# A change to a kernel

A Trainium2 kernel in raw Bass. Each change is traced through the code before it is run; then its result is given, and at the end why.

## The inputs

From the reference program:

~~~python
D_MODEL = 2048
BATCH = 1
SEQ = 256
DEPTH = 1
SGU_WIDTH = D_MODEL // 2
SGU_CHUNK = 128
SGU_GROUPS = 8
SGU_GROUP_DIM = SGU_WIDTH // SGU_GROUPS
HY_WIDTH = D_MODEL // 2
HY_ORDER = 2
HY_SHORT = 3
HY_EMB = 33
HY_BANDS = (HY_EMB - 1) // 2
HY_FILTER_HIDDEN = 64
HY_DIRS = 2
HY_DECAY_TARGET = 1e-2
HY_FAST_DECAY = 0.3
HY_SLOW_DECAY = 1.5
HY_FILTER_INIT_SCALE = 0.05
N_BRANCHES = 2
D_FF = 4 * D_MODEL
IN_WIDTH = 2 * SGU_WIDTH + (HY_ORDER + 1) * HY_WIDTH + N_BRANCHES * D_MODEL
N_MOD = 6
DEEPNORM_ALPHA = (2.0 * DEPTH) ** 0.25
DEEPNORM_BETA = (8.0 * DEPTH) ** -0.25
LN_EPS = 1e-5
DEPTH_2 = 2
PLE_DIM = 256
POOL_EXPAND = 2
E_POOL = POOL_EXPAND * D_MODEL
POOL_WINDOWS = (2, 4, 8, 16)
N_POOL_GROUPS = len(POOL_WINDOWS)
G_POOL = E_POOL // N_POOL_GROUPS
N_HEADS = D_MODEL // 128
Q_RANK = 512
KV_RANK = 512
NOPE_DIM = 128
ROPE_DIM = 64
V_DIM = 128
QK_DIM = NOPE_DIM + ROPE_DIM
E_MLA = N_HEADS * V_DIM
ROPE_THETA = 10000.0
Q_BLOCK = 128
NEG_INF = -1e30
def setup_inputs(seed=0):
    out = dict(first_inputs(seed))
    for name, value in second_inputs(seed + 1).items():
        if name != "x":
            out[name + "_2"] = value
    return out
def setup_inputs(seed=0):
    import zlib
    import numpy as np
    out = dict(_drawn_inputs(seed))
    spreads = {}
    factors = {'b_ada': 4.589,
     'b_in': 8.0,
     'sgu_ln_g': 8.0,
     'sgu_ln_b': 8.0,
     'sgu_b': 8.0,
     'hy_conv_b': 8.0,
     'hy_w1': 5.372,
     'hy_b1': 8.0,
     'hy_w2': 4.528,
     'hy_b2': 8.0,
     'hy_freq': 8.0,
     'hy_w3': 4.513,
     'b_o': 4.278,
     'b_m1': 8.0,
     'b_m2': 3.976,
     'post_norm_2': 2.74,
     'pool_scale_2': 3.306,
     'mla_q_norm_2': 5.577,
     'mla_kv_norm_2': 3.804,
     'ple_norm_2': 23.172}
    for name, (base, spread) in spreads.items():
        noise = np.random.default_rng([zlib.crc32(name.encode()), seed]).standard_normal(out[name].shape)
        drawn = base * np.exp(spread * noise) if base else spread * noise
        out[name] = __import__('jax').numpy.asarray(drawn.astype(out[name].dtype))
    for name, factor in factors.items():
        out[name] = (out[name] * factor).astype(out[name].dtype)
    return out
~~~

## The kernel

This version passes the check below. Parts that the changes do not touch are left out, as marked.

~~~python
from contextlib import ExitStack
import math
import numpy as np
import concourse.bass as bass
from concourse import mybir
from concourse.alu_op_type import AluOpType as ALU
F32 = mybir.dt.float32
F32R = mybir.dt.float32r
I32 = mybir.dt.int32
ACT = mybir.ActivationFunctionType
AX = mybir.AxisListType
ds = bass.ds
P = 128
S = 256
# ... lines 15 to 18 left out
CH = 512
UNIT = 2048
HALF = UNIT // 2
SLOTS = 4
# ... lines 23 to 38 left out
def tables():
# ... lines 40 to 52 left out
    for j, width in enumerate((2, 4, 8, 16)):
        for to in range(S):
            n = min(to + 1, width)
            pool[j, to - n + 1:to + 1, to] = 1.0 / n
            pool[j, to, to] -= 1.0
# ... lines 58 to 64 left out
STREAM = [
# ... lines 66 to 74 left out
class Stage:
    def __init__(self, kinds, first, rounds, chunks):
        self.first, self.rounds, self.chunks = first, rounds, chunks
        self.pattern = "".join(f + r for f, r in chunks)
        self.length = len(self.pattern)
        self.kinds = kinds
        self.size = UNIT
        self.columns = False
        assert rounds == 1 or self.length % SLOTS == 0
    def _line(self, of, i, at_least=False):
        values = [of(r) for r in range(self.rounds)]
        if isinstance(i, int):
            return values[i]
        slope = of(self.rounds - 1) - of(self.rounds - 2) if self.rounds > 1 else 0
        offset = max(v - slope * r for r, v in enumerate(values) if r)
        assert at_least or all(v == offset + slope * r for r, v in enumerate(values))
        return i * slope + offset
    def load(self, i, j):
        return self._line(lambda r: self.first + r * self.length + j, i)
    def before(self, kind, i, j):
        return self._line(lambda r: self.kinds[:self.first + r * self.length + j].count(kind), i)
    def slot(self, j):
        return (self.first + j) % SLOTS
    def landed(self, i, j):
        return self._line(lambda r: 16 * ((self.first + r * self.length + j) // SLOTS + 1), i)
    def freed(self, kind, i, j):
        return self._line(lambda r: self.kinds[:max(self.first + r * self.length + j - SLOTS + 1, 0)].count(kind),
                          i, at_least=True)
    def half(self, i, j):
        return self._line(lambda r: 2 * self.kinds[:self.first + r * self.length + j].count("w"), i)
    def half_slot(self, j, half):
        return (2 * self.kinds[:self.first + j].count("w") + half) % SLOTS
def stages():
    out, kinds = {}, "".join("".join(f + r for f, r in chunks) * n for _, n, chunks in STREAM)
    first = 0
    for name, rounds, chunks in STREAM:
        out[name] = Stage(kinds, first, rounds, chunks)
        first += rounds * out[name].length
    out["k_pe"].size = KT * ROPE
    for name in ("proj0", "proj1"):
        out[name].columns = True
    return out
def rounds(eng, stage, body, last=False):
    n = stage.rounds
# ... lines 119 to 125 left out
def block_kernel(nc, a, out):
    ctx = ExitStack()
    ST = stages()
    def sem(name):
        return ctx.enter_context(nc.semaphore(name))
    ctx.enter_context(nc.sbuf_tensor("slab", [P, 207 * KB // 4], F32))
    def at(name, kb, shape, dt=F32):
        return nc.alloc_sbuf_tensor_at(name, [P, *shape], dt, offset=16512 + int(kb * KB))
    raw = [at(f"raw{i}", 8 * i, [UNIT]) for i in range(SLOTS)]
    w_hi = [at(f"w_hi{i}", 32 + 4 * i, [HALF], F32R) for i in range(SLOTS)]
    w_lo = [at(f"w_lo{i}", 48 + 4 * i, [HALF], F32R) for i in range(SLOTS)]
# ... lines 137 to 182 left out
    pool_stage = [at("pool_stage0", 184, [2, CH]), at("pool_stage1", 198, [2, CH])]
    p_tm = at("p_tm", 184, [4, S])
    p_hi = at("p_hi", 176, [4, S], F32R)
    p_lo = at("p_lo", 180, [4, S], F32R)
    mix_out_tm = [at("mix_out_tm0", 80, [2, D]), at("mix_out_tm1", 120, [2, D])]
    post_g = [at("post_g0", 96, [D]), at("post_g1", 112, [D])]
    proj = [at("proj0", 112, [2, D]), at("proj1", 136, [2, D])]
    x2_hi = at("x2_hi", 128, [KT, S], F32R)
    x2_lo = at("x2_lo", 144, [KT, S], F32R)
    gate_sig_tm = [at(f"gate_sig_tm{i}", 160 + 4 * i, [2, CH]) for i in range(2)]
    q_tm = at("q_tm", 120, [2, HEADS, QK])
    kv_tm = at("kv_tm", 144, [2, HEADS, NOPE + VD])
    lat = at("lat", 144, [2, 2, CH])
    mla_gate_out = [at(f"mla_gate_out{i}", 168 + 4 * i, [2, CH]) for i in range(2)]
    rope_t = at("rope_t", 112, [4, HEADS, ROPE // 2])
    mla_sig = [at(f"mla_sig{i}", 112 + 4 * i, [2, CH]) for i in range(2)]
    lat_junk = at("lat_junk", 152, [4, CH])
    q_hi = at("q_hi", 152, [4, S], F32R)
    q_lo = at("q_lo", 156, [4, S], F32R)
    k_pe = at("k_pe", 198, [2, ROPE])
    k_peT = at("k_peT", 118, [S])
    qk_fm = [at(f"qk_fm{i}", 112 + 2 * i, [2, S]) for i in range(2)]
    q_peT = [at(f"q_peT{i}", 116 + i, [S]) for i in range(2)]
    score = [at(f"score{i}", 184 + 1.5 * i, [3, P]) for i in range(2)]
    probT = [at(f"probT{i}", 187 + 1.5 * i, [3, P]) for i in range(2)]
    prob = [at(f"prob{i}", 198.5 + 1.5 * i, [3, P]) for i in range(2)]
    g_tm = at("g_tm", 80, [2, D])
    mask = at("mask", 96, [3, P])
    y_fm = [at(f"y_fm{i}", 190 + 4 * i, [4, S]) for i in range(2)]
    sgu_raw = at("sgu_raw", 190, [8, P])
    rows_a = at("rows_a", 194, [P])
    rows_b = at("rows_b", 194.5, [P])
    rows_c = at("rows_c", 195, [P])
    rows_d = at("rows_d", 195.5, [P])
    bias_bc = [at(f"bias_bc{i}", 198 + 2 * i, [CH]) for i in range(2)]
    ident = at("ident", 202, [P])
    fm_a = at("fm_a", 202.5, [P])
    fm_b = at("fm_b", 203, [P])
    fm_c = at("fm_c", 189.5, [120])
    mod = at("mod", 203.5, [6, KT])
    cond = at("cond", 204, [KT])
    sig_c = at("sig_c", 204.0625, [KT])
    ones = at("ones", 204.125, [2])
    stats = at("stats", 204.25, [2, 4, 6])
    mv = at("mv", 204.5, [2, 2])
    rstd = at("rstd", 204.5625, [2, 2])
    warm = at("warm", 204.625, [2])
    ones_m = at("ones_m", 205, [P])
    pos_i = at("pos_i", 188, [P], I32)
    pos_f = at("pos_f", 188.5, [P])
    pos = at("pos", 205.625, [2])
    freq = at("freq", 189, [ROPE // 2])
    ang_n = at("ang_n", 189.25, [2, ROPE // 2])
    rope_cos = at("rope_cos", 205.75, [2, ROPE // 2])
    rope_sin = at("rope_sin", 206, [2, ROPE // 2])
    eps = at("eps", 204.59375, [2])
    out_ss = at("out_ss", 206.25, [2, 2, 4])
    h_ss = at("h_ss", 206.3125, [4, 2, 4])
    rms = at("rms", 206.4375, [6, 3, 2])
    fm_d = at("fm_d", 206.59375, [2 * KT])
    lat_ss = at("lat_ss", 206.875, [3, 4])
    sm_max = at("sm_max", 206.75, [4, 2])
    sm_sum = at("sm_sum", 206.78125, [4, 2])
    sm_inv = at("sm_inv", 206.8125, [4, 2])
    COL = dict(pool_scale=0, q_norm=32, kv_norm=36, sgu_b=40, c=48, ln1_g=64, ln1_b=80, b1=96, b2=97, freq=98, skip=100)
    CONV = dict(z=0, w=24, b=96)
    ps = ctx.enter_context(nc.psum_tensor("ps", [P, 8, CH], F32))
# ... lines 250 to 256 stand in the diff
    half_used = sem("half_used")
    ada_added = sem("ada_added")
    acc_zeroed = sem("acc_zeroed")
    acc_ready = [sem(f"acc_ready{i}") for i in range(2)]
    ada_summed = sem("ada_summed")
    mod_ready = sem("mod_ready")
    pair_empty = sem("pair_empty")
    fm_full = sem("fm_full")
    fm_empty = sem("fm_empty")
    fm_hi = sem("fm_hi")
    fm_lo = sem("fm_lo")
    vectors_in = sem("vectors_in")
    hidden_in = sem("hidden_in")
    matrices_in = sem("matrices_in")
    sgu_turned = sem("sgu_turned")
    x_loaded = sem("x_loaded")
    vectors_out = sem("vectors_out")
    sgu_wT_out = sem("sgu_wT_out")
    setup_tr = sem("setup_tr")
    rows_zeroed = sem("rows_zeroed")
    ones_set = sem("ones_set")
    c_sig = sem("c_sig")
    cond_ready = sem("cond_ready")
    hid_mm = sem("hid_mm")
    hid_red = sem("hid_red")
    hid_sin = sem("hid_sin")
    filt_mm = sem("filt_mm")
    filt_win = sem("filt_win")
    filt_sum = sem("filt_sum")
    spec_mm = sem("spec_mm")
    spec_copied = sem("spec_copied")
    spec_stored = [sem(f"spec_stored{i}") for i in range(2)]
    bias_full = [sem(f"bias_full{i}") for i in range(2)]
    gelu_done = sem("gelu_done")
    sgu_consts = sem("sgu_consts")
    v_step = sem("v_step")
    s_step = sem("s_step")
    g_step = sem("g_step")
    var_ready = sem("var_ready")
    std_ready = sem("std_ready")
    vn_ready = sem("vn_ready")
    sgu_mm = sem("sgu_mm")
    sgu_out = sem("sgu_out")
    z_fm_ready = sem("z_fm_ready")
    conv_done = sem("conv_done")
    tm_full = sem("tm_full")
    tm_ready = sem("tm_ready")
    spec_in = sem("spec_in")
    hy_f = sem("hy_f")
    hy_prod = sem("hy_prod")
    hy_i = sem("hy_i")
    hy_gated = sem("hy_gated")
    gate_sig = sem("gate_sig")
    gate_stored = [sem(f"gate_stored{i}") for i in range(2)]
    gate_loaded = [sem(f"gate_loaded{i}") for i in range(2)]
    mix_ready = sem("mix_ready")
    mix_turned = sem("mix_turned")
    x_again = sem("x_again")
    normed_ready = sem("normed_ready")
    bias_o_in = sem("bias_o_in")
    ln_in = [sem(f"ln_in{i}") for i in range(2)]
    prep_done = sem("prep_done")
    y_ready = sem("y_ready")
    g2_ready = sem("g2_ready")
    ff_ready = sem("ff_ready")
    ln2_in = sem("ln2_in")
# ... lines 323 to 335 left out
    lat_ready = sem("lat_ready")
    lat_sq = sem("lat_sq")
    mla_silu = sem("mla_silu")
    mla_gate_stored = [sem(f"mla_gate_stored{i}") for i in range(2)]
    g_loaded = sem("g_loaded")
    angles = sem("angles")
    sines = sem("sines")
    pos_ready = sem("pos_ready")
    mask_ready = sem("mask_ready")
    k_peT_ready = sem("k_peT_ready")
    qk_turned = sem("qk_turned")
    qk_out = sem("qk_out")
    qpe_out = sem("qpe_out")
    scored = sem("scored")
    score_ready = sem("score_ready")
    prob_ready = sem("prob_ready")
    prob_turned = sem("prob_turned")
    probT_out = sem("probT_out")
    k_peT_out = sem("k_peT_out")
    o_mm = sem("o_mm")
    o_ready = sem("o_ready")
    out_stored = sem("out_stored")
    MIXER, PROJ, GATE = ("pool_out", "w_out"), ("proj0", "proj1"), ("gate0", "gate1")
    M_LN = (26, 46)
    M_MIXER, M_PROJ, M_GATE = (74, 107), (78, 111), (82, 115)
    RES_H, RES_GATE = (4, 12), (8, 16)
    RMS_X2, RMS_OUT, RMS_H, RMS_H2 = 0, (1, 4), (2, 5), 3
    H_FM = (53, 67)
    DIRECT = dict(mixed=0, ln1=4, ln2=12, pooled=20, scaled=28, p=36, h=(37, 51), h2=41, q=45, kv=46, o=47)
    block = ctx.enter_context(nc.Block())
    N_VECTORS = 21
    ADA_COLS = [0, 1, 3, 2, 4, 5]
    ADA_ACC = [0, 1, 1, 0, 1, 0]
    ADA_NTH = [1, 1, 2, 2, 3, 3]
    IN_COLS = ([W1, W1 + CH, 0, CH] + [2 * W1 + W1 * part_n + CH * b for b in range(2) for part_n in range(3)] +
               [5 * W1 + CH * n for n in range(8)])
    def chunk_end(st, i, c):
        pattern = "".join(f + r for f, r in st.chunks[:c + 1])
        return st.half(i, pattern.rindex("w")) + 2
    def end(st):
        return chunk_end(st, st.rounds - 1, len(st.chunks) - 1)
    def wait_apart(eng, semaphore, value):
        if not isinstance(value, int):
            eng.wait_ge(ones_set, 4)
        eng.wait_ge(semaphore, value)
    WIDE = ("w_o", "m2", "pool_out", "w_out", "gate1")
    def raw_half(st, j, half):
        n = st.size // 2
        if st.columns:
            return raw[st.slot(j)][:].rearrange("p (k c n) -> p c k n", k=2, c=2)[:, half]
        return raw[st.slot(j)][:, half * n:(half + 1) * n]
    def by_ktile(st, part):
        return part.rearrange("p (k n) -> p k n", k=2) if st.columns else part
    def pair_bank(m, t):
        return ps[:, 2 * (m % 2) + t, :]
    def cols(c):
        return slice(c * CH, (c + 1) * CH)
    def wait_chunk(eng, st, c, t):
        if c < 3:
            eng.wait_ge(half_used, chunk_end(st, c if st.rounds > 1 else 0, c if st.rounds == 1 else 0))
        elif t == 0:
            eng.wait_ge(first_done, 1 + [ST[name] for name in WIDE].index(st))
        else:
            eng.wait_ge(half_used, end(st))
    @block.sync
    def _(sync):
        def load(st, i, j, src):
# ... lines 403 to 419 stand in the diff
        def ada(n, block_n):
            col = ADA_COLS[block_n] * D
            return w_ada[:, ds(n, 1), col:col + D]
        def load_bias(n, col):
            slot = n % 2
            if n >= 2:
                sync.wait_ge(pair_empty, min(n - 1, 3) if n <= 11 else n - 1)
            sync.dma_start(bias_bc[slot][:], a["b_in"][0, col:col + CH].partition_broadcast(P)) \
                .then_inc(bias_full[slot], 16)
        st = ST["ada"]
        for i in range(8):
            for j in range(4):
                load(st, i, j, ada(4 * (i % 4) + j, i // 4))
        w_in = a["w_in"][0]
        chunk = 0
        kk = 0
        for name in ("in_vu", "in_h", "in_h2", "in_g"):
            st = ST[name]
            for i in range(st.rounds):
                w = 0
                for j, kind in enumerate(st.pattern):
                    if kind == "a":
                        load(st, i, j, ada(kk % 16, 2 + kk // 16))
                        kk += 1
                        continue
                    load(st, i, j, by_chunk(w_in, w % 4, IN_COLS[chunk]))
                    if w % 4 == 2 and name in ("in_vu", "in_g"):
                        load_bias(chunk, IN_COLS[chunk])
                    w += 1
                    chunk += w % 4 == 0
        st = ST["mix"]
        w = b = 0
        for j, kind in enumerate(st.pattern):
            if kind == "a":
                load(st, 0, j, ada(b, 4))
                b += 1
            else:
                src = a["w_branch_a"][0] if w % 4 < 2 else a["w_branch_b"][0]
                load(st, 0, j, by_chunk(src, w % 2, w // 4 * CH))
                w += 1
        st = ST["w_o"]
        w = 0
        for j, kind in enumerate(st.pattern):
            if kind == "a":
                load(st, 0, j, ada(b, 4))
                b += 1
            else:
                load(st, 0, j, by_chunk(a["w_o"][0], w % 4, w // 4 * CH))
                w += 1
        w_m1 = a["w_m1"][0]
        def m1(name, before, with_ada):
            st = ST[name]
            def body(i):
                w = b = 0
                for j, kind in enumerate(st.pattern):
                    if kind == "a":
                        load(st, i, j, ada(i * 4 + b, 5))
                        b += 1
                    else:
                        load(st, i, j, by_chunk(w_m1, w % 4, i * (2 * CH) + (before + w // 4) * CH))
                        w += 1
            if with_ada:
                for i in range(st.rounds):
                    body(i)
            else:
                rounds(sync, st, body)
        m1("m1a", 0, True)
        m1("m1b", 8, False)
        def out_chunks(name, w):
            st = ST[name]
            for c in range(st.rounds):
                for j in range(st.length):
                    load(st, c, j, by_chunk(w, j, c * CH))
        out_chunks("m2", a["w_m2"][0])
        def chunks(st, w, col):
            per = KT // 4
            rounds(sync, st, lambda i: [load(st, i, j, by_chunk(w, j % per, i * (2 * CH) + (j // per) * CH + col))
                                        for j in range(st.length)])
        w_pool = a["pool_w_in_2"][0]
        chunks(ST["pool_u"], w_pool, 0)
        st = ST["pool_g"]
        w_group = a["pool_w_group_2"][0].rearrange("g (k p) n -> p g k n", p=P)
        def pool_round(i):
            j = 0
            for c in range(2):
                for q in range(2):
                    src = w_group[:, ds(i, 1), 4 * q:4 * q + 4, c * CH:(c + 1) * CH].rearrange("p g k n -> p (g k) n")
                    load(st, i, j, src)
# ... lines 508 to 511 left out
        rounds(sync, st, pool_round)
# ... lines 513 to 519 left out
        st = ST["mla_in"]
# ... lines 521 to 542 left out
    def _(pool):
# ... lines 544 to 577 left out
        for slot in range(2):
# ... lines 579 to 642 left out
    def _(pe):
        mm = nc.tensor.matmul
        def products(st, i, j, half, kt, hi, lo, banks, first, last, tiles=(0, 1)):
            slot = st.half_slot(j, half)
            pe.wait_ge(lo_split, st.half(i, j) + half + 1)
            for c in range(2):
                wh, wl = (w[slot][:, c * CH:(c + 1) * CH] for w in (w_hi, w_lo))
                k = kt + c if isinstance(kt, int) else kt[0]
                start, stop = (first and c == 0, last and c == 1) if isinstance(kt, int) else (first, last)
# ... lines 652 to 660 left out
            elif last and half == 1:
# ... lines 662 to 664 left out
        def chunk(st, i, c, m, m_static, hi, lo, kts=KT, middle=None):
            j = sum(len(f + r) for f, r in st.chunks[:c])
            if not isinstance(m, int) or m >= 2:
                pe.wait_ge(pair_empty, m - 1)
            kt = 0
            for kind in "".join(st.chunks[c]):
                if kind == "w":
# ... lines 672 to 677 left out
        def units(st, i, m, hi, lo, which, tiles=(0, 1), c=0, ready=None):
            base = sum(len(f + r) for f, r in st.chunks[:c])
            loads = [base + j for j, kind in enumerate("".join(st.chunks[c])) if kind == "w"]
            for u in which:
                if ready:
                    ready(u)
                for half in range(2):
                    k = 4 * (u % 4) if hi is x_hi else 4 * u
                    products(st, i, loads[u], half, k + 2 * half, hi, lo, pair(m % 2), u + half == 0,
                             u == len(loads) - 1 and half == 1, tiles)
        def split_units(st, i, m, hi, lo, which, c=0, ready=None):
# ... lines 689 to 691 left out
        def turned_chunk(st, m, g, turn_q, hi, lo, ahead=False):
# ... lines 693 to 712 left out
        def chunk_fm(st, i, c, m):
# ... lines 714 to 716 left out
            for kind in "".join(st.chunks[c]):
                if kind == "w":
                    for half in range(2):
                        slot = st.half_slot(j, half)
                        pe.wait_ge(lo_split, st.half(i, j) + half + 1)
                        for e in range(2):
                            k = kt + e
                            for ct in range(4):
                                wh, wl = (w[slot][:, e * CH + ct * P:e * CH + (ct + 1) * P] for w in (w_hi, w_lo))
                                to = ps[:, 2 * (m % 2) + ct // 2, ct % 2 * S:(ct % 2 + 1) * S]
                                mm(to, wl, x_hi[:, k, :], start=k == 0 and ct % 2 == 0, stop=False,
                                   skip_group_check=True)
                                mm(to, wh, x_hi[:, k, :], start=False, stop=False, skip_group_check=True)
                                ins = mm(to, wh, x_lo[:, k, :], start=False, stop=k == KT - 1,
# ... lines 731 to 734 left out
        def turn(g, src, q, slot=None):
            slot = g % 2 if slot is None else slot
            if not isinstance(g, int) or g >= 2:
                pe.wait_ge(fm_empty, g - 1)
            for k in range(4):
                for t in range(2):
                    ins = nc.tensor.transpose(fm_ps[slot][:, k, t * P:(t + 1) * P],
                                              src[:, t, (4 * q + k) * P:(4 * q + k + 1) * P], ident[:])
# ... lines 743 to 774 left out
        for it in range(4):
# ... lines 776 to 791 left out
            for m, src in ((0, h_sum), (1, h_bwd)):
                for f in range(2):
                    for t in range(2):
                        ins = mm(ps[:, 2 * m + f, :], dft[:, m, t, f * P:(f + 1) * P], src[:, t, :],
# ... lines 796 to 805 left out
        def first_chunk(st, groups, kts=KT):
# ... lines 807 to 811 left out
        FIRST = {st: [j for j, k in enumerate(st.pattern) if k == "w"][:4] for st in ST.values()}
        st = ST["in_vu"]
# ... lines 814 to 818 left out
        st = ST["in_h"]
# ... lines 820 to 828 left out
        st = ST["in_h2"]
# ... lines 830 to 861 left out
        def inverse(n):
            pe.wait_ge(hy_prod, n + 1)
            for ct in range(4):
                for m, part in enumerate((prod_re[:], spec[:, 2:4])):
                    for f in range(2):
                        ins = mm(ps[:, 4 + ct // 2, ct % 2 * S:(ct % 2 + 1) * S], part[:, f, ct * P:(ct + 1) * P],
                                 dft[:, 2 + m, f, :], start=m + f == 0, stop=m + f == 2)
            ins.then_inc(fm_full if n % 2 else hy_i, 1)
        st = ST["in_g"]
# ... lines 871 to 877 left out
        def yb(part):
            return lambda k: hy_r[k // 4][:, part, k % 4, :]
        st = ST["mix"]
# ... lines 881 to 896 left out
        st = ST["w_o"]
# ... lines 898 to 900 left out
        units(st, 0, 26, x_hi, x_lo, range(2), ready=mixed_turned)
        pe.wait_ge(mix_ready, 4)
        turn(11, mixed[1], 0)
        units(st, 0, 26, x_hi, x_lo, range(2, 4), ready=mixed_turned)
# ... lines 905 to 911 left out
        st = ST["m1a"]
# ... lines 913 to 916 left out
        def m1_round(st, before):
            def body(i):
                for c in range(2):
                    n = i * 2 + (before + c)
                    if isinstance(n, int) and n == 0:
# ... lines 922 to 924 left out
                    if not isinstance(n, int) or n > 0:
# ... lines 926 to 928 left out
        rounds(pe, st, m1_round(st, 0))
        rounds(pe, ST["m1b"], m1_round(ST["m1b"], 8))
        st = ST["m2"]
# ... lines 932 to 947 left out
        st = ST["pool_u"]
        pe.wait_ge(g2_ready, 1)
        turned_chunk(st, 50, 32, lambda q: turn_normed(32, q, 4), x_hi, x_lo)
        def pool_turn(g, n_group, c):
            pe.wait_ge(fm_empty, g - 1)
            slot = (g % 2) if isinstance(g, int) else c
# ... lines 954 to 990 left out
        st = ST["pool_out"]
# ... lines 992 to 1018 left out
        st = ST["mla_in"]
# ... lines 1020 to 1031 left out
        st = ST["k_pe"]
        pe.wait_ge(pair_empty, 91)
        for half in range(2):
            pe.wait_ge(lo_split, st.half(0, 0) + half + 1)
# ... lines 1036 to 1063 left out
                ins = nc.tensor.transpose(ps[0:ROPE, 2, t * P:(t + 1) * P], q_tm[:, t, h, NOPE:QK],
                                          ident[:])
            ins.then_inc(qk_turned, 1)
        def head_score(h):
            pe.wait_ge(qk_out, h + 1)
            pe.wait_ge(qpe_out, h + 1)
            if h >= 2:
                pe.wait_ge(score_ready, h - 1)
            qk, qp = qk_fm[h % 2], q_peT[h % 2]
            for t in range(2):
                keys = slice(0, (t + 1) * P)
                bank = ps[:, 3 + h % 2, t * P:(2 * t + 1) * P]
                mm(bank, qk[:, 0, t * P:(t + 1) * P], qk[:, 1, keys], start=True, stop=False)
                ins = mm(bank, qp[0:ROPE, t * P:(t + 1) * P], k_peT[0:ROPE, keys], start=False, stop=True)
            ins.then_inc(scored, 1)
        def head_prob(h):
            pe.wait_ge(prob_ready, 2 * (h + 1))
            if h >= 2:
                pe.wait_ge(probT_out, h - 1)
            for b in range(3):
                ins = nc.tensor.transpose(ps[:, 5 + h % 2, b * P:(b + 1) * P], prob[h % 2][:, b], ident[:])
            ins.then_inc(prob_turned, 1)
        def head_value(h):
            pe.wait_ge(probT_out, h + 1)
            if h >= 1:
                pe.wait_ge(o_ready, h)
            v = kv_tm[:, :, h, NOPE:NOPE + VD]
            pt = probT[h % 2]
            mm(ps[:, 7, 0:P], pt[:, 0], v[:, 0], start=True, stop=True)
            mm(ps[:, 7, P:2 * P], pt[:, 1], v[:, 0], start=True, stop=False)
            mm(ps[:, 7, P:2 * P], pt[:, 2], v[:, 1], start=False, stop=True).then_inc(o_mm, 1)
        pe.wait_ge(pair_empty, 107)
        pe.wait_ge(fm_empty, 63)
        for t in range(2):
            ins = nc.tensor.transpose(ps[0:ROPE, 7, t * P:(t + 1) * P], k_pe[:, t, :], ident[:])
        ins.then_inc(k_peT_ready, 1)
        for step in range(HEADS + 3):
            if step < HEADS:
                head_turn(step)
            if step == 0:
                pe.wait_ge(k_peT_out, 1)
            if 0 <= step - 1 < HEADS:
                head_score(step - 1)
            if 0 <= step - 2 < HEADS:
                head_prob(step - 2)
            if 0 <= step - 3 < HEADS:
                head_value(step - 3)
        pe.wait_ge(o_ready, HEADS)
        st = ST["w_out"]
        turned_chunk(st, 107, 63, lambda q: turn_heads(63 + q, q), x_hi, x_lo)
        for c in (1, 2, 3):
            pe.wait_ge(pair_empty, 107 + c - 1)
            (units if c < 3 else split_units)(st, c, 107 + c, x_hi, x_lo, range(4))
        projection(1)
        turned_chunk(ST["gate1"], 115, 67, lambda q: turn_h(1, q), x_hi, x_lo, True)
        for c in (1, 2, 3):
            pe.wait_ge(pair_empty, 115 + c - 1)
            (units if c < 3 else split_units)(ST["gate1"], c, 115 + c, x_hi, x_lo, range(4))
    @block.scalar
    def _(act):
        steps = [0]
        def then(ins):
            steps[0] += 1
            ins.then_inc(s_step, 1)
            act.wait_ge(s_step, steps[0])
        def round_unit(st, i, j):
            for half in range(2):
# ... lines 1131 to 1138 stand in the diff
            nc.scalar.copy(by_ktile(st, w_hi[st.half_slot(j, half)][:, 0:n]), raw_half(st, j, half)).then_inc(hi_split, 1)
        def run_at(st, i, hooks):
            n = 0
            for j, kind in enumerate(st.pattern):
                for half in range(2 if kind == "w" else 0):
                    if n in hooks:
                        hooks[n]()
                    round_half(st, i, j, half)
                    n += 1
            if n in hooks:
                hooks[n]()
        def run(st, i, hook, before=None, tail=None):
            j = 0
            if before and isinstance(i, int) and i == 0:
                before()
            for c, (front, rest) in enumerate(st.chunks):
                for n, kind in enumerate(front + rest):
                    if n == len(front):
                        hook(i, c)
                    if kind == "w":
                        round_unit(st, i, j)
                    j += 1
                if not rest:
                    hook(i, c)
                if tail:
                    tail(i, c)
        def no(i, c):
            pass
        def group(g, s, hi, read):
            group_read(g, s, read)
            group_round(g, s, hi)
        def group_read(g, s, read):
            y = y_fm[s % 2]
            act.wait_ge(fm_full, g + 1)
            if s >= 2:
                act.wait_ge(fm_lo, s - 1)
            ps_g = fm_ps[g % 2]
            if read is None:
                ins = nc.scalar.copy(y[:], ps_g)
            else:
                for k in range(4):
                    ins = read(k, y[:, k], ps_g[:, k])
            ins.then_inc(fm_empty, 1)
        def group_round(g, s, hi):
            act.wait_ge(fm_empty, g + 1)
            nc.scalar.copy(hi, y_fm[s % 2][:]).then_inc(fm_hi, 1)
        def direct(g, hi, scale=None, slot=None):
            act.wait_ge(fm_full, g + 1)
            bank = fm_ps[g % 2 if slot is None else slot]
            if scale is None:
                ins = nc.scalar.copy(hi, bank)
            else:
                for k in range(4):
                    ins = nc.scalar.activation(hi[:, k], bank[:, k], ACT.Copy, scale=scale[:, k:k + 1])
            ins.then_inc(direct_hi, 1)
        def direct_affine(g, q, scale, bias):
            act.wait_ge(fm_full, g + 1)
            for k in range(2):
                n = 4 * q + k
                ins = nc.scalar.activation(x_hi[:, n], fm_ps[g % 2][:, k], ACT.Identity, scale=scale[:, n:n + 1],
                                           bias=bias[:, n:n + 1])
            ins.then_inc(direct_hi, 1)
            act.wait_ge(y_ready, q + 1 if g < 16 else q + 5)
            nc.scalar.copy(x_hi[:, 4 * q + 2:4 * q + 4], y_fm[q % 2][:, 2:4]).then_inc(direct_hi, 1)
        def affine(scale, bias, q):
            def read(k, o, i):
                n = 4 * q + k
                if bias is None:
# ... lines 1207 to 1234 left out
        for dst, src in vectors:
            act.dma_start(dst, src).then_inc(vectors_in, 16)
        for n, (dst, src) in enumerate(matrices):
            act.dma_start(dst, src).then_inc(hidden_in if n < 4 else matrices_in, 16)
# ... lines 1239 to 1249 left out
        for it in range(4):
# ... lines 1251 to 1254 left out
            to = spec_out[slot][:].rearrange("p a n -> p (a n)")
            nc.scalar.copy(to, ps[:, 0:4, :].rearrange("p a n -> p (a n)")).then_inc(spec_copied, 1)
            act.wait_ge(spec_copied, it + 1)
            act.dma_start(spec_dram[it // 2, it % 2], to).then_inc(spec_stored[slot], 16)
# ... lines 1259 to 1266 left out
        def gelu(n):
            act.wait_ge(pair_empty, n + 1)
            part = vu[:, n // 2, :, (n % 2) * CH:(n % 2 + 1) * CH]
            nc.scalar.activation(part, part, ACT.Gelu).then_inc(gelu_done, 1)
        st = ST["in_vu"]
# ... lines 1272 to 1303 left out
        st = ST["in_h"]
# ... lines 1305 to 1332 left out
        st = ST["in_g"]
# ... lines 1334 to 1337 left out
        def mix_hook(_, c):
# ... lines 1339 to 1342 left out
            elif c == 3:
# ... lines 1344 to 1346 left out
            elif c % 2 == 0 and c >= 4:
# ... lines 1348 to 1356 left out
        def relu2(n, c):
            wait_apart(act, fm_full, n + 17)
            if isinstance(n, int) and n == 0:
# ... lines 1360 to 1374 left out
        def m1a_round(i):
            if isinstance(i, int) and i == 0:
# ... lines 1377 to 1380 left out
        rounds(act, ST["m1a"], m1a_round)
        rounds(act, ST["m1b"], lambda i: run(ST["m1b"], i, m1_hook(8)))
# ... lines 1383 to 1572 left out
            act.wait_ge(qk_turned, h + 1)
            if h >= 2:
                act.wait_ge(scored, h - 1)
            nc.scalar.copy(qk_fm[h % 2][:].rearrange("p a s -> p (a s)"), ps[:, h % 2, :]).then_inc(qk_out, 1)
        def head_exp(h):
            act.wait_ge(score_ready, h + 1)
            if h >= 2:
                act.wait_ge(prob_turned, h - 1)
            for t in range(2):
                blocks = slice(t, 2 * t + 1)
                nc.scalar.activation(prob[h % 2][:, blocks], score[h % 2][:, blocks], ACT.Exp,
                                     bias=sm_max[:, h % 4, t:t + 1], accum_out=sm_sum[:, h % 4, t:t + 1]) \
                    .then_inc(prob_ready, 1)
        def head_probT(h):
            act.wait_ge(prob_turned, h + 1)
            if h >= 2:
                act.wait_ge(o_mm, h - 1)
            nc.scalar.copy(probT[h % 2][:].rearrange("p b k -> p (b k)"), ps[:, 5 + h % 2, 0:3 * P]) \
                .then_inc(probT_out, 1)
        def o_operand(q):
            direct(63 + q, x_hi[:, 4 * q:4 * q + 4])
        def attention():
            act.wait_ge(pair_empty, 107)
            for step in range(HEADS + 2):
                if step < HEADS:
                    head_turned(step)
                if 0 <= step - 1 < HEADS:
                    head_exp(step - 1)
                if 0 <= step - 2 < HEADS:
                    head_probT(step - 2)
            for q in range(2):
                o_operand(q)
        run_at(ST["w_out"], 0, {4: attention, 6: lambda: o_operand(2), 8: lambda: o_operand(3)})
        for c in (1, 2, 3):
            run_at(ST["w_out"], c, {4: lambda: both_squares(1, c - 1)})
        mixer_end(1)
        for t in range(2):
            gate_sigmoid(1, 3, (t,))
    @block.vector
    def _(dve):
        steps = [0]
        tt, tsc, stt = nc.vector.tensor_tensor, nc.vector.tensor_scalar, nc.vector.scalar_tensor_tensor
        def then(ins):
            steps[0] += 1
            ins.then_inc(v_step, 1)
            dve.wait_ge(v_step, steps[0])
        def rest_unit(st, i, j):
            for half in range(2):
                rest_half(st, i, j, half)
        def rest_half(st, i, j, half):
            dve.wait_ge(hi_split, st.half(i, j) + half + 1)
            n = st.size // 2
            slot = st.half_slot(j, half)
            tt(by_ktile(st, w_lo[slot][:, 0:n]), raw_half(st, j, half),
               by_ktile(st, w_hi[slot][:, 0:n].bitcast(F32)), ALU.subtract).then_inc(lo_split, 1)
        def run_at(st, i, hooks, ada=None):
            n = n_a = 0
            for j, kind in enumerate(st.pattern):
                if kind == "a":
                    block_n, kk = ada(i, n_a)
                    add_ada(st, i, j, block_n, kk)
                    n_a += 1
                for half in range(2 if kind == "w" else 0):
                    if n in hooks:
                        hooks[n]()
                    rest_half(st, i, j, half)
                    n += 1
# ... lines 1640 to 1646 stand in the diff
            if not isinstance(done, int) or done > 0:
                dve.wait_ge(ada_added, done)
            buf = acc[ADA_ACC[block_n]]
            stt(out=buf[:], in0=raw[st.slot(j)][:], scalar=cond[:, ds(kk, 1)], in1=buf[:], op0=ALU.mult,
                op1=ALU.add).then_inc(ada_added, 1)
        def run(st, i, hook, ada=None, before=None, tail=None):
            j = n_a = 0
            if before and isinstance(i, int) and i == 0:
                before()
            for c, (front, rest) in enumerate(st.chunks):
                for n, kind in enumerate(front + rest):
                    if n == len(front):
                        hook(i, c)
                    if kind == "w":
                        rest_unit(st, i, j)
                    else:
                        block_n, kk = ada(i, n_a)
                        add_ada(st, i, j, block_n, kk)
                        n_a += 1
                    j += 1
                if not rest:
                    hook(i, c)
                if tail:
                    tail(i, c)
        def direct_rest(g, d, hi, lo, scale=None):
            dve.wait_ge(direct_hi, d + 1)
            bank = fm_ps[g % 2]
            if scale is None:
                ins = tt(lo, bank, hi.bitcast(F32), ALU.subtract)
            else:
                for k in range(4):
                    ins = stt(out=lo[:, k], in0=bank[:, k], scalar=scale[:, k:k + 1], in1=hi[:, k].bitcast(F32),
                              op0=ALU.mult, op1=ALU.subtract)
            ins.then_inc(fm_empty, 1)
        def group_rest(s, hi, lo):
            dve.wait_ge(fm_hi, s + 1)
            tt(lo, y_fm[s % 2][:], hi.bitcast(F32), ALU.subtract).then_inc(fm_lo, 1)
        dve.wait_ge(vectors_in, 16 * N_VECTORS)
        nc.vector.tensor_copy(pos_f[0:2, :], pos_i[0:2, :]).then_inc(pos_ready, 1)
        dve.wait_ge(setup_tr, 1)
        then(nc.vector.tensor_copy(pos[:], ps[:, 4, 2 * P:2 * P + 2]))
        nc.vector.tensor_copy(fm_a[:], ps[:, 4, 0:P])
        nc.vector.tensor_copy(fm_c[:], ps[:, 4, 3 * P:3 * P + 120])
        nc.vector.tensor_copy(fm_d[:], ps[:, 4, 264:296])
        nc.vector.tensor_copy(fm_b[:], ps[:, 4, P:2 * P]).then_inc(vectors_out, 1)
        dve.wait_ge(vectors_out, 1)
        dve.wait_ge(c_sig, 1)
        then(tt(cond[:], sig_c[:], fm_b[:, COL["c"]:COL["c"] + KT], ALU.mult))
        def sine_arg(buf, n, k):
            then(tsc(n, buf, INV_2PI, MAGIC, ALU.mult, ALU.add))
            then(tsc(n, n, MAGIC, None, ALU.subtract))
            for c in TWO_PI:
                then(stt(out=buf, in0=n, scalar=-c, in1=buf, op0=ALU.mult, op1=ALU.add))
            return tsc(buf, buf, SIN_MAX, -SIN_MAX, ALU.min, ALU.max)
        def hidden(layer):
            dve.wait_ge(hid_mm, layer + 1)
            bias = fm_b[0:HID, COL["b1"] + layer:COL["b1"] + layer + 1]
            freq = fm_b[0:HID, COL["freq"]:COL["freq"] + 1]
            then(tsc(hid_arg[0:HID, :], ps[0:HID, 0, 0:S], bias, freq, ALU.add, ALU.mult))
            sine_arg(hid_arg[0:HID, :], hid_n[0:HID, :], layer).then_inc(hid_red, 1)
        def filters(it):
            c = it % 2
            dve.wait_ge(filt_mm, it + 1)
            if it:
                dve.wait_ge(spec_mm, it)
            win = window[:, :, c * CH:(c + 1) * CH]
            tt(h_fwd[:], ps[:, 4:6, :], win, ALU.mult)
# ... lines 1714 to 1720 left out
        st = ST["ada"]
# ... lines 1722 to 1731 left out
        def out_of_pair(st, i, c, m, out_):
# ... lines 1733 to 1736 left out
            bias = bias_bc[m % 2][:].unsqueeze(1).to_broadcast([P, 2, CH])
# ... lines 1738 to 1748 left out
        def conv_sides(n):
            dve.wait_ge(z_fm_ready, n + 1)
            z, to = z_fm[n % 2], hy[n // 3]
            col = n % 3 * (W1 // P) + n // 3 * 4
            for tap in (0, 2):
                for ct in range(4):
                    o, i = to[:, n % 3, ct], z[:, ct]
# ... lines 1756 to 1765 left out
        st = ST["in_vu"]
        for i in range(2):
            run(st, i, in_vu, lambda i, n: (2, 4 * i + n))
        def moments(src, width, t):
            for n in range(width // CH):
                ins = nc.vector.bn_stats(stats[:, t, n, :], src[:, t, n * CH:(n + 1) * CH])
# ... lines 1772 to 1797 left out
        st = ST["in_h"]
# ... lines 1799 to 1845 left out
        def in_g(i, c):
# ... lines 1847 to 1855 left out
            elif n:
# ... lines 1857 to 1862 left out
        st = ST["in_g"]
        for i in range(4):
            run(st, i, in_g, lambda i, n: (3, 4 * i + n))
        st = ST["mix"]
# ... lines 1867 to 1879 left out
        def mix_hook(_, n):
# ... lines 1881 to 1887 left out
            elif i:
# ... lines 1889 to 1894 left out
        def wide(part):
            return part.unsqueeze(1).to_broadcast([P, 2, CH])
        def branch_add(which, st, c, tiles=(0, 1)):
            part = slice(tiles[0], tiles[-1] + 1)
# ... lines 1899 to 1901 left out
            ins = tt(tmp[:, part], ps[:, 2 * (m % 2):2 * (m % 2) + 2, :][:, part],
                     gate.unsqueeze(1).to_broadcast([P, len(tiles), CH]), ALU.mult)
# ... lines 1904 to 1908 left out
            then(tt(res[:, part, cols(c)], res[:, part, cols(c)], tmp[:, part], ALU.add))
# ... lines 1910 to 1940 left out
        def normalize(q):
            for t in range(2):
                part = res[:, t, cols(q)]
                ins = tsc(part, part, mv[:, t, 0:1], rstd[:, 1, t:t + 1], ALU.subtract, ALU.mult)
            ins.then_inc(normed_ready, 1)
        def affine_rest(g, q, d, scale, bias):
# ... lines 1947 to 1956 left out
            for k in (0, 2):
                dve.wait_ge(direct_hi, d + 2 * q + 1 + k // 2)
                part = slice(4 * q + k, 4 * q + k + 2)
                ins = tt(x_lo[:, part], y[:, k:k + 2], x_hi[:, part].bitcast(F32), ALU.subtract)
            ins.then_inc(fm_empty, 1)
        def copy_pair(st, i, c, slot, to, free=None):
            dve.wait_ge(half_used, chunk_end(st, i, c))
            if free is not None:
                dve.wait_ge(fm_full, free)
            nc.vector.tensor_copy(to, ps[:, 2 * slot:2 * slot + 2, :]).then_inc(pair_empty, 1)
        def m1_out(st, i, c, n):
            copy_pair(st, i, c, c, ff_stage[c][:], n + 15 if not isinstance(n, int) or n >= 2 else None)
        run(ST["w_o"], 0, w_o_hook, lambda i, n: (4, 8 + n), tail=w_o_tail)
        def m1_hook(st, base):
            def hook(i, c):
                if c:
                    m1_out(st, i, 0, i * 2 + base)
                elif not isinstance(i, int) or i:
                    m1_out(st, i - 1, 1, i * 2 + (base - 1))
                elif base:
# ... lines 1977 to 1997 left out
        def m1a_round(i):
            ada = lambda i, n: (5, i * 4 + n)
            if isinstance(i, int) and i == 0:
# ... lines 2001 to 2005 left out
        rounds(dve, ST["m1a"], m1a_round)
        rounds(dve, ST["m1b"], lambda i: run(ST["m1b"], i, m1_hook(ST["m1b"], 8)))
# ... lines 2008 to 2020 left out
        def ff_prepare(c):
# ... lines 2022 to 2025 left out
            part = res[:, :, cols(c)]
            then(tt(bias, bias, acc[0][:, cols(c)], ALU.mult))
            then(stt(out=shift, in0=shift, scalar=ALPHA, in1=bias, op0=ALU.mult, op1=ALU.add))
            then(stt(out=part, in0=part, scalar=ALPHA, in1=wide(gain), op0=ALU.mult, op1=ALU.mult))
            tt(part, part, wide(shift), ALU.add).then_inc(prep_done, 1)
# ... lines 2031 to 2071 left out
        def x2_out(c):
            if c == 0:
                dve.wait_ge(ln2_in, 32)
            for n in (c, c + 1):
                dve.wait_ge(fm_full, 33 + n)
                part = res[:, :, cols(n)]
                then(tt(part, part, wide(ln2_g[:, cols(n)]), ALU.mult))
                tt(part, part, wide(ln2_b[:, cols(n)]), ALU.add).then_inc(res_ready, 1)
        def sum_squares(k, src):
            nc.vector.reduce_sum(rms[:, k, 0], src, axis=AX.X).then_inc(rms_sum, 1)
# ... lines 2082 to 2102 left out
        def pool_product(i, c):
# ... lines 2104 to 2106 left out
            if not isinstance(n, int) or n >= 2:
# ... lines 2108 to 2161 left out
        def gate_add(layer, c, tiles=(0, 1)):
            dve.wait_ge(pair_empty, M_GATE[layer] + c + 1 + (tiles == (1,)))
            part = slice(tiles[0], tiles[-1] + 1)
            gated = gate_sig_tm[c % 2][:, part]
            then(tt(gated, gated, proj[layer][:, part, cols(c)], ALU.mult))
            tt(res[:, part, cols(c)], res[:, part, cols(c)], gated, ALU.add).then_inc(res_ready, 1)
# ... lines 2168 to 2247 left out
        def latent_out(st, n, m, to):
            copy_pair(st, 0, n, m % 2, to[:, :, n * CH:(n + 1) * CH])
# ... lines 2250 to 2255 left out
        def rotate_heads(t):
            x = q_tm[:, t, :, NOPE:QK]
            cos, sin = (tb[:, t].unsqueeze(1).to_broadcast([P, HEADS, ROPE // 2]) for tb in (rope_cos, rope_sin))
# ... lines 2259 to 2331 left out
def kernel(**inputs):
# ... lines 2333 to 2338 left out
    for name, value in {**inputs, **tables()}.items():
        v = _np.ascontiguousarray(value)
        arrays[f"in_{name}"] = v
        aps[name] = nc.dram_tensor(f"in_{name}", v.shape, _mybir.dt.from_np(v.dtype), kind="ExternalInput").ap()
    out = nc.dram_tensor("out", (1, S, D), _mybir.dt.float32, kind="ExternalOutput").ap()
    block_kernel(nc, aps, out)
    return _run(nc, [arrays], core_ids=[0]).results[0]["out"]
~~~

## The check

Each version is built for the chip and then run in the instruction-level simulator with its race detector on. The run must end, and the outputs must be finite and agree with the reference within bounds. A version can fail by a data race, a semaphore race, a deadlock, NaN or inf, wrong values, a read of memory that it has not written, or a refusal by the build. The simulator fills memory that was never written with NaN and refuses most reads of bytes that still belong to an earlier tile. The race detector takes semaphore waits and drains, with what follows from them, as order. Queue order serves between TensorE's matmuls and transposes, except in the row-tile case below; on another engine it does not order a compute instruction's write after an earlier compute instruction's read, whatever the distance. It also counts as data races, when nothing orders them, two engines on one PSUM bank and 32-partition quadrant, reads included; two matmuls from different row tiles of one tiling mode into one bank and quadrant; and two Pool instructions in which different Q7 cores both read or both write the same 16 partitions, the cores being counted from each operand's start partition. A wait on an engine's compute instruction covers its earlier compute instructions. Most reads of SBUF or PSUM bytes last written under another tensor's name are refused, padding included.

## Change 1, to the kernel above

~~~diff
--- before.py
+++ after.py
@@ -250,7 +250,7 @@
     fm_ps = [ps[:, 4 + 2 * g:6 + 2 * g, :].rearrange("p a (b s) -> p (a b) s", s=S) for g in range(2)]
     spec_dram = nc.dram_tensor("spec_dram", [2, 2, P, 4 * CH], F32).ap()
     gate_dram = nc.dram_tensor("gate_dram", [S, 2 * D], F32).ap()
-    raw_full = [sem(f"raw_full{i}") for i in range(SLOTS)]
+    raw_full = [[sem(f"raw_full{i}_{half}") for half in range(2)] for i in range(SLOTS)]
     hi_split = sem("hi_split")
     lo_split = sem("lo_split")
     first_done = sem("first_done")
@@ -403,17 +403,30 @@
             slot = st.slot(j)
             kind = st.pattern[j]
             used_w, used_a = st.freed("w", i, j) * 2, st.freed("a", i, j)
-            if not isinstance(used_w, int) or used_w > 0:
-                wait_apart(sync, lo_split, used_w)
+            early = True
+            if isinstance(i, int):
+                before = st.first + i * st.length + j - SLOTS
+                early = before >= 0 and st.kinds[before] == "w" and not st.columns and st.size == UNIT
+                for other in ST.values():
+                    if other.first <= before < other.first + other.rounds * other.length:
+                        early = early and not other.columns and other.size == UNIT
             if not isinstance(used_a, int) or used_a > 0:
                 wait_apart(sync, ada_added, used_a)
-            size = 1
-            for n in src.shape[1:]:
-                size *= n
-            dst = raw[slot][:, 0:size]
-            if len(src.shape) == 3:
-                dst = dst.rearrange("p (k n) -> p k n", k=src.shape[1])
-            sync.dma_start(dst, src).then_inc(raw_full[slot], 16)
+            for half in range(2):
+                used = used_w - 1 if early and half == 0 else used_w
+                if not isinstance(used, int) or used > 0:
+                    wait_apart(sync, lo_split, used)
+                if st.columns:
+                    to = raw[slot][:].rearrange("p (k c n) -> p c k n", k=2, c=2)[:, half]
+                    part = src[:, :, half * CH:(half + 1) * CH]
+                elif kind == "a":
+                    to = raw[slot][:, half * HALF:(half + 1) * HALF].unsqueeze(1)
+                    part = src[:, :, half * HALF:(half + 1) * HALF]
+                else:
+                    k, n = src.shape[1] // 2, st.size // 2
+                    to = raw[slot][:, half * n:(half + 1) * n].rearrange("p (k n) -> p k n", k=k)
+                    part = src[:, half * k:(half + 1) * k]
+                sync.dma_start(to, part).then_inc(raw_full[slot][half], 16)
         def by_chunk(w, q, col, kts=4, width=CH):
             return w.rearrange("(k p) n -> p k n", p=P)[:, kts * q:kts * (q + 1), ds(col, width)]
         w_ada = a["w_ada"][0].rearrange("(k p) n -> p k n", p=P)
@@ -1131,8 +1144,7 @@
                 round_half(st, i, j, half)
         def round_half(st, i, j, half):
             h = st.half(i, j) + half
-            if half == 0:
-                act.wait_ge(raw_full[st.slot(j)], st.landed(i, j))
+            act.wait_ge(raw_full[st.slot(j)][half], st.landed(i, j))
             if not isinstance(h, int) or h >= SLOTS:
                 act.wait_ge(half_used, h - (SLOTS - 1))
             n = st.size // 2
@@ -1640,7 +1652,8 @@
             if n in hooks:
                 hooks[n]()
         def add_ada(st, i, j, block_n, kk):
-            dve.wait_ge(raw_full[st.slot(j)], st.landed(i, j))
+            for half in range(2):
+                dve.wait_ge(raw_full[st.slot(j)][half], st.landed(i, j))
             done = st.before("a", i, j)
             if isinstance(done, int) and done % 16 == 0:
                 dve.wait_ge(acc_ready[ADA_ACC[block_n]], 16 * ADA_NTH[block_n])
~~~

### Trace

1. Hunks in order.
- `raw_full` goes from 4 semaphores to 4×2, one per slot and half.
- `load` on the sync queue: one DMA into `raw[slot]` becomes two. The `ada_added` wait moves first. The `lo_split` wait is made per half, with `used_w - 1` for half 0 when `early`. The destination and source views are new.
- `round_half` (ScalarE) waits `raw_full[slot][half]` for each half.
- `add_ada` (VectorE) waits both halves.

2. Semaphores. Four are added. The printed `sem(...)` names plus the 13 hidden lines come to well under 200, against the 256 on the core, of which some are reserved. Values are unchanged: every load puts exactly 16 on each half semaphore, and `landed` = 16*(index//4+1). Load 0 gives 16 on slot 0, load 4 gives 32, and load 31 (slot 3) gives 16*8 = 128. Every branch of `load` reaches `then_inc(raw_full[slot][half], 16)` for both halves, `a`, columns and `k_pe` included, so neither count can lag.

3. Shapes, kind `a`. `w_ada[:, ds(n, 1), col:col + D]` is [128,1,2048]. `part` is [128,1,1024], and `to` is 1024 elements with `unsqueeze(1)`, also [128,1,1024]. The two halves cover 0..2047, all that `add_ada` reads.

4. Shapes, kind `w`. `by_chunk` gives [128,4,512], so k=2, n=1024 and `to` is [128,2,512] at half*1024. `raw_half` reads `half * n:(half + 1) * n` with the same n, so each half DMA fills exactly what its round reads. `pool_round` gives `p (g k) n` = [128,4,512], and slicing 2 of the merged dimension is static on top of a dynamic offset. For `k_pe`, size is KT*ROPE = 1024. Its load is in hidden lines, but 1024 elements in a 3-D source split by an even k give halves of 512, matching `st.size // 2`.

5. Columns stages. `to` is `"p (k c n) -> p c k n"` at c=half, shape [128,2,512], the very expression of `raw_half`. The source slice takes columns half*512.. of each k row. With k=2 and a full UNIT the source rows are 1024 wide, and the old flat layout put element (k, c, n) at k*1024+c*512+n. The new writes land there too. The source call is hidden; its shape is fixed by the old rearrange and the reader.

6. Does `used_w - 1` release half 0 soon enough but not too soon? `freed("w")` counts `w` in `kinds[:index-3]`, which includes the occupant at index-4. If that is the W-th `w`, `used_w` = 2W; its half 0 is the (2W-1)-th `lo_split` and its half 1 the 2W-th. `lo_split` comes only from `rest_half` in stream order, after `dve.wait_ge(hi_split, ...)`. So 2W-1 means ScalarE's copy and VectorE's subtract of half 0 are both complete. The new DMA writes elements 0..1023, while half 1's readers use 1024..2047. They are disjoint.

7. What if the occupant was `a`? `st.kinds[before] == "w"` makes `early` False; both halves wait `used_w`, and `ada_added` >= `used_a` includes that occupant. In stage `ada`, load 4 waits `ada_added` >= 1, load 31 waits >= 28, and `used_w` is 0, so no `lo_split` wait. `before` is negative for loads 0..3: `early` is False by short circuit, and no wait is needed.

8. What if the occupant was `w` and the new load is `a`, as in `in_vu` or `m1a`? Half 0 goes early into 0..1023, disjoint again; half 1 waits 2W. `add_ada` waits both halves before its whole-slot read.

9. Mixed layouts. Columns half 0 touches 0..511 and 1024..1535, so an early write would hit unread bytes of a regular half 1. `not st.columns` blocks it one way, and the loop over `ST.values()` with `not other.columns and other.size == UNIT` blocks it for a columns or `k_pe` predecessor. `st.size == UNIT` keeps `k_pe` itself late.

10. Register rounds. There `early` stays True with no check. Could the occupant be `a` or columns? `_line` leaves round 0 out of its offset, so registers stand for rounds >= 1, and `length % SLOTS == 0` is asserted for rounds > 1, so index-4 lies in the same stage. Stages with `a` (`ada`, `in_vu`, `in_h`, `in_g`, `mix`, `w_o`, `m1a` through `with_ada`) use Python integers on sync. `m1b`, `pool_u` and `pool_g` load only chunks. The `proj` stages are loaded in hidden lines 513 to 542; a 256-row matrix over 2048 columns in 1024-column units is 2 loads, shorter than SLOTS, so the assert makes them single-round. `at_least` can only make `used_w` larger than exact, and minus 1 stays sufficient. For `m1b` with 4 loads per chunk and 2 chunks, the slope is 8 per round, 16 after doubling, so the value is exact. The expression `used_w - 1` has the form already used in `pe.wait_ge(pair_empty, m - 1)`.

11. Can two DMAs in flight share a half semaphore? The Trainium skill's DMA page warns that completions of one can fill another's count. DMA k+1 on [slot][0] is issued after `lo_split` 2W-1, which follows `hi_split`, which follows ScalarE's wait on [slot][0]. For half 1 the chain is the same with 2W. For `a`, `ada_added` follows both VectorE waits. Each increment is therefore ordered after the preceding wait, and at most one DMA per semaphore is open.

12. ScalarE half 1. Formerly half 0's wait covered the whole unit; now half 1 waits its own semaphore before `nc.scalar.copy`. VectorE's raw read is behind `hi_split` h+1, which carries that wait. Both `run` and `run_at` go through `round_half`, so no printed reader skips it.

13. Deadlock? Moving `ada_added` ahead of `lo_split` on sync leaves the same set before half 1, and half 0 needs no more than before. ScalarE's half 0 copy can start sooner. Half 1's DMA waits only for the slot's old content, consumed earlier in the stream by both engines, never for the new half 0. `load_bias` sits between whole loads as before, so no cycle appears.

14. Weighing. No fault is found. The riskiest access is the early half-0 DMA over a slot whose half 1 is still being read. It is closed by `used = used_w - 1 if early and half == 0 else used_w` together with the layout guard, and in register rounds by the stage being uniform. The remaining doubt is the hidden load calls for `k_pe` and the `proj` stages, and how the builder takes twice the dynamic DMAs. The forecast is a pass.

Verdict before the run: it passes the check (chance of passing: 88 in 100).

### Result

The version passed the check. It also gave the right result on a Trainium2 chip.

## Why change 1 passed

A near version failed with a data race:

~~~text
RaceCondition: Single-core race (core 0)
WRITE(raw0_49) without proper synchronization with prior op WRITE(raw0_49) that updates raw_full0_1 to 1760, but this WRITE only waited on raw_full0_1 >= 1744. Both are SDMA packets (numbered per (queue, engine) ring, over the whole run, in the order their producers registered them): prior is packets on HWDGE queue of SP (qSPDynamicHW) engines 0,1,2,3,4,5,6,7,8,9,10,11,12,13,14,15 (#885 on engine 0); current is packets on HWDGE queue of SP (qSPDynamicHW) engines 0,1,2,3,4,5,6,7,8,9,10,11,12,13,14,15 (#892 on engine 0): same ring (engine 0), but no packet from #885 up to (not including) #892 ca [cut]
[cut]
~~~

From that version to this one:

~~~diff
--- before.py
+++ after.py
@@ -404,6 +404,11 @@
             kind = st.pattern[j]
             used_w, used_a = st.freed("w", i, j) * 2, st.freed("a", i, j)
-            before = st.first + i * st.length + j - SLOTS if isinstance(i, int) else None
-            early = before is None or (before >= 0 and st.kinds[before] == "w")
+            early = True
+            if isinstance(i, int):
+                before = st.first + i * st.length + j - SLOTS
+                early = before >= 0 and st.kinds[before] == "w" and not st.columns and st.size == UNIT
+                for other in ST.values():
+                    if other.first <= before < other.first + other.rounds * other.length:
+                        early = early and not other.columns and other.size == UNIT
             if not isinstance(used_a, int) or used_a > 0:
                 wait_apart(sync, ada_added, used_a)
~~~

The riskiest access is the half-0 DMA issued on `used_w - 1`. That wait shows only that half 0 of the old load was split. Half 1 of the old load may still be unread, or may not even have landed.

This is harmless only if the new half 0 misses the old half 1. In the regular layout it does: elements 0..1023 against 1024..2047. In a columns stage, half 0 is 0..511 and 1024..1535, and half 1 is 512..1023 and 1536..2047, so mixing the layouts overlaps. A `k_pe` half 1 (512..1023) also lies under a regular half 0.

The near version set `early` from `st.kinds[before] == "w"` alone. Its message shows two unordered writes to `raw0`. The prior one brings `raw_full0_1` to 1760 = 16 × 110, load index 436. The later one is known only to follow 1744 = 16 × 109. So the old half 1 may still be in flight when new data is written over it; likely the later write is the half 0 of load 440. The message does not name the stages.

The lines `not st.columns and st.size == UNIT` and `not other.columns and other.size == UNIT` turn `early` off at those joins, so half 0 waits for all of `used_w`. The overlap comes from the code. The rule that a full completion count is needed before landed data may be assumed is in the Trainium skill's DMA page.

The trace in hindsight. The forecast was right. Step 9 decided it: it found the overlap of columns half 0 with a regular half 1 and named the guard. Step 6 closed the regular case and step 11 the order on each half semaphore.



Steps 6 and 9 argued from bytes still unread; the near run shows the write-after-write form, where the old half 1 may not have landed. Step 5 (source shape of the columns loads), step 4 (the `k_pe` source) and step 10 (`proj` round count, and registers standing for rounds >= 1) rested on left-out lines. The pass settles for the simulator the doubts about those calls and about the doubled dynamic DMAs; the separate chip run also gave the right result.

To carry over. When a buffer's refill is split into parts released one by one, check at every join of two layouts or sizes that the part written early misses every byte of the old part not yet known to have landed and been read.
